# Final gated-embedding stage split into two passes so that the last block's expert gathers overlap it, with new PSUM bank sharing in the transpose helper

A Trainium2 kernel in Tile, reviewed for correctness before it was run.

## The reference

~~~python
import jax, jax.numpy as jnp
from jax import lax
import numpy as np
D_MODEL = 2048
BATCH = 1
SEQ = 512
DEPTH = 1
HEAD_DIM = 128
N_Q_HEADS = 8
N_KV_HEADS = 2
Q_GROUP = N_Q_HEADS // N_KV_HEADS
ATTN_W = N_Q_HEADS * HEAD_DIM
KV_W = N_KV_HEADS * HEAD_DIM
Q_BLOCK = 128
ROPE_AXIS_DIM = HEAD_DIM // 2
ROPE_THETA = 10000.0
GRID_W = 64
CONV_W = D_MODEL // 2
CONV_K = 3
OFF_Q = 0
OFF_K = OFF_Q + ATTN_W
OFF_V = OFF_K + KV_W
OFF_CH = OFF_V + KV_W
OFF_CB = OFF_CH + CONV_W
OFF_CC = OFF_CB + CONV_W
OFF_GA = OFF_CC + CONV_W
OFF_GC = OFF_GA + D_MODEL
W_IN = OFF_GC + D_MODEL
PEER_HEADS = 8
PEER_N_KEYS = 128
PEER_N_EXPERTS = PEER_N_KEYS * PEER_N_KEYS
PEER_DK = 256
PEER_HALF = PEER_DK // 2
PEER_TOPK = 16
PEER_CHUNK = 128
PLE_DIM = 256
EPS = 1e-6
kernel_name = 'hybrid_gqa_shortconv_peer_encoder_block'
def rms_norm(x, g):
    xf = x.astype(jnp.float32)
    y = xf * lax.rsqrt(jnp.mean(xf * xf, axis=-1, keepdims=True) + EPS)
    return (y * g.astype(jnp.float32)).astype(x.dtype)
def axial_rope_tables(S):
    rows = S // GRID_W
    row = jnp.repeat(jnp.arange(rows, dtype=jnp.int32), GRID_W, total_repeat_length=S)
    col = jnp.tile(jnp.arange(GRID_W, dtype=jnp.int32), rows)
    inv = ROPE_THETA ** (-jnp.arange(0, ROPE_AXIS_DIM, 2, dtype=jnp.float32) / ROPE_AXIS_DIM)
    ang_r = row.astype(jnp.float32)[:, None] * inv[None, :]
    ang_c = col.astype(jnp.float32)[:, None] * inv[None, :]
    ang = jnp.concatenate([ang_r, ang_r, ang_c, ang_c], axis=-1)
    return jnp.cos(ang), jnp.sin(ang)
def apply_rope(x, cos, sin):
    xf = x.astype(jnp.float32)
    xs = xf.reshape(*x.shape[:-1], 2, 2, ROPE_AXIS_DIM // 2)
    rot = jnp.stack([-xs[..., 1, :], xs[..., 0, :]], axis=-2).reshape(x.shape)
    return (xf * cos[None, :, None, :] + rot * sin[None, :, None, :]).astype(x.dtype)
def block_attention(q, k, v):
    B, S = q.shape[0], q.shape[1]
    nblk = S // Q_BLOCK
    qb = q.reshape(B, nblk, Q_BLOCK, N_KV_HEADS, Q_GROUP, HEAD_DIM).transpose(1, 0, 3, 4, 2, 5)
    kt = k.transpose(0, 2, 1, 3)
    vt = v.transpose(0, 2, 1, 3)
    scale = HEAD_DIM ** -0.5
    def one_block(qblk):
        s = jnp.einsum('bkgqd,bksd->bkgqs', qblk, kt).astype(jnp.float32) * scale
        pr = jax.nn.softmax(s, axis=-1).astype(vt.dtype)
        return jnp.einsum('bkgqs,bksd->bkgqd', pr, vt)
    o = lax.map(one_block, qb)
    return o.transpose(1, 0, 4, 2, 3, 5).reshape(B, S, ATTN_W)
def short_conv(u, w):
    return lax.conv_general_dilated(
        u, w[:, None, :].astype(u.dtype), window_strides=(1,), padding=((1, 1),),
        dimension_numbers=('NWC', 'WIO', 'NWC'), feature_group_count=u.shape[-1])
def peer(h, w_q, sub_keys, u, v):
    B, S, D = h.shape
    T = B * S
    hc = h.reshape(T // PEER_CHUNK, PEER_CHUNK, D)
    def one_chunk(xc):
        q = (xc @ w_q).reshape(PEER_CHUNK, PEER_HEADS, 2, PEER_HALF)
        s = jnp.einsum('thpc,hpnc->thpn', q, sub_keys).astype(jnp.float32)
        sv, si = lax.top_k(s, PEER_TOPK)
        cand = (sv[:, :, 0, :, None] + sv[:, :, 1, None, :]).reshape(PEER_CHUNK, PEER_HEADS, PEER_TOPK * PEER_TOPK)
        cidx = (si[:, :, 0, :, None] * PEER_N_KEYS + si[:, :, 1, None, :]).reshape(PEER_CHUNK, PEER_HEADS, PEER_TOPK * PEER_TOPK)
        tv, tpos = lax.top_k(cand, PEER_TOPK)
        eidx = jnp.take_along_axis(cidx, tpos, axis=-1)
        gate = jax.nn.softmax(tv, axis=-1).astype(xc.dtype)
        a = jnp.einsum('td,thkd->thk', xc, u[eidx])
        hid = jax.nn.gelu(a, approximate=False) * gate
        return jnp.einsum('thk,thkd->td', hid, v[eidx])
    return lax.map(one_chunk, hc).reshape(B, S, D)
def setup_inputs(seed: int = 0) -> dict:
    key = jax.random.key(seed)
    ks = jax.random.split(key, 20)
    f32 = jnp.float32
    nrm = lambda k, shape, s: jax.random.normal(k, shape, f32) * s
    gain = lambda k, shape: 1.0 + 0.05 * jax.random.normal(k, shape, f32)
    return {
        'x': nrm(ks[0], (BATCH, SEQ, D_MODEL), 1.0),
        'p': nrm(ks[1], (DEPTH, BATCH, SEQ, PLE_DIM), 1.0),
        'g_mix': gain(ks[2], (DEPTH, D_MODEL)),
        'w_in': nrm(ks[3], (DEPTH, D_MODEL, W_IN), D_MODEL ** -0.5),
        'g_q': gain(ks[4], (DEPTH, HEAD_DIM)),
        'g_k': gain(ks[5], (DEPTH, HEAD_DIM)),
        'conv_w': nrm(ks[6], (DEPTH, CONV_K, CONV_W), CONV_K ** -0.5),
        'w_attn_out': nrm(ks[7], (DEPTH, ATTN_W, D_MODEL), ATTN_W ** -0.5),
        'w_conv_out': nrm(ks[8], (DEPTH, CONV_W, D_MODEL), CONV_W ** -0.5),
        'w_out': nrm(ks[9], (DEPTH, D_MODEL, D_MODEL), D_MODEL ** -0.5),
        'g_ffn': gain(ks[10], (DEPTH, D_MODEL)),
        'w_peer_q': nrm(ks[11], (DEPTH, D_MODEL, PEER_HEADS * PEER_DK), D_MODEL ** -0.5),
        'peer_sub_keys': nrm(ks[12], (DEPTH, PEER_HEADS, 2, PEER_N_KEYS, PEER_HALF), PEER_HALF ** -0.5),
        'peer_u': nrm(ks[13], (DEPTH, PEER_N_EXPERTS, D_MODEL), D_MODEL ** -0.5),
        'peer_v': nrm(ks[14], (DEPTH, PEER_N_EXPERTS, D_MODEL), PEER_HEADS ** -0.5),
        'g_ple': gain(ks[15], (DEPTH, D_MODEL)),
        'w_ple': nrm(ks[16], (DEPTH, PLE_DIM, D_MODEL), PLE_DIM ** -0.5),
        'w_ple_gate': nrm(ks[17], (DEPTH, D_MODEL, D_MODEL), D_MODEL ** -0.5),
    }
def reference(x, p, g_mix, w_in, g_q, g_k, conv_w, w_attn_out, w_conv_out, w_out,
              g_ffn, w_peer_q, peer_sub_keys, peer_u, peer_v, g_ple, w_ple, w_ple_gate):
    B, S, _ = x.shape
    cos, sin = axial_rope_tables(S)
    for i in range(DEPTH):
        h = rms_norm(x, g_mix[i])
        z = h @ w_in[i]
        q = z[..., OFF_Q:OFF_K].reshape(B, S, N_Q_HEADS, HEAD_DIM)
        k = z[..., OFF_K:OFF_V].reshape(B, S, N_KV_HEADS, HEAD_DIM)
        v = z[..., OFF_V:OFF_CH].reshape(B, S, N_KV_HEADS, HEAD_DIM)
        c_h = z[..., OFF_CH:OFF_CB]
        c_b = z[..., OFF_CB:OFF_CC]
        c_c = z[..., OFF_CC:OFF_GA]
        gate_a = z[..., OFF_GA:OFF_GC]
        gate_c = z[..., OFF_GC:W_IN]
        q = apply_rope(rms_norm(q, g_q[i]), cos, sin)
        k = apply_rope(rms_norm(k, g_k[i]), cos, sin)
        y_attn = block_attention(q, k, v) @ w_attn_out[i]
        y_conv = (c_b * short_conv(c_c * c_h, conv_w[i])) @ w_conv_out[i]
        merged = jax.nn.sigmoid(gate_a) * y_attn + jax.nn.sigmoid(gate_c) * y_conv
        x = x + merged @ w_out[i]
        x = x + peer(rms_norm(x, g_ffn[i]), w_peer_q[i], peer_sub_keys[i], peer_u[i], peer_v[i])
        x = x + (p[i] @ w_ple[i]) * jax.nn.sigmoid(rms_norm(x, g_ple[i]) @ w_ple_gate[i])
    return x
_drawn_inputs = setup_inputs
def setup_inputs(seed=0):
    import zlib
    import numpy as np
    out = dict(_drawn_inputs(seed))
    spreads = {}
    factors = {'g_q': 8.0, 'g_k': 7.56, 'g_ple': 6.606}
    for name, (base, spread) in spreads.items():
        noise = np.random.default_rng([zlib.crc32(name.encode()), seed]).standard_normal(out[name].shape)
        drawn = base * np.exp(spread * noise) if base else spread * noise
        out[name] = __import__('jax').numpy.asarray(drawn.astype(out[name].dtype))
    for name, factor in factors.items():
        out[name] = (out[name] * factor).astype(out[name].dtype)
    return out
~~~

## The kernel before

This version passed the check below.

Parts that the change does not touch are left out, as marked.

~~~python
from contextlib import ExitStack
import numpy as np
import concourse.bass as bass
import concourse.tile as tile
from concourse import mybir
from concourse._compat import with_exitstack
F32 = mybir.dt.float32
F32R = mybir.dt.float32r
BF16 = mybir.dt.bfloat16
I32 = mybir.dt.int32
U32 = mybir.dt.uint32
AF = mybir.ActivationFunctionType
ALU = mybir.AluOpType
AX = mybir.AxisListType
P = 128
D = 2048
S = 512
NB = S // P
KC = D // P
HD = 128
NQ, NKV = 8, 2
ATTN_W = 1024
KV_W = 256
CONV_W = 1024
OFF_CH = ATTN_W + 2 * KV_W
OFF_CB = OFF_CH + CONV_W
OFF_CC = OFF_CB + CONV_W
OFF_GA = OFF_CC + CONV_W
OFF_GC = OFF_GA + D
W_IN = OFF_GC + D
PH = 8
TOPK = 16
PLE = 256
EPS = 1e-6
GRID_W = 64
NE = 16384
KKY = 2
WSG = 1
BGQ = 2.2
WSR = 8
BGA = 1.0
BGE = 0
LA = 24
BGV = 1.5
WSP = 8
WS0 = 4
BGF = 1.6
EV0 = 2
BG0 = 1.2
BGU = 1.5
BG1 = 2.2
BG2 = 1.5
BGD = 1.7
STEP = 2.45
VB = 7
WSH = 8
LAGC = 8
AHEAD = 3
NACT = 1
NROWS = 4
@with_exitstack
def block_kernel(ctx: ExitStack, tc: tile.TileContext, a, out):
    nc = tc.nc
    ctx.enter_context(tc.manual_schedule())
    def pool(name, bufs=1, **kw):
        return tc.tile_pool(name=name, bufs=bufs, **kw)
    cp = ctx.enter_context(pool("const"))
    wp = ctx.enter_context(pool("wts", side="right"))
    dp = ctx.enter_context(pool("dram", space=bass.MemoryType.DRAM))
    pp = ctx.enter_context(pool("psum", space=bass.MemoryType.PSUM))
    LOW, HIGH = ("b0", "b1", "b2", "b3"), ("b4", "b5", "b6", "b7")
    highs = ExitStack()
    high = [highs.enter_context(pool("psum_high", space=bass.MemoryType.PSUM))]
    every = [LOW + HIGH]
    banks_used = {}
    def bank(name, group=None):
        group = group or every[0]
        i = banks_used[group] = banks_used.get(group, -1) + 1
        tag = group[i % len(group)]
        return (pp if tag in LOW else high[0]).tile([P, 512], F32, name=name, tag=tag, bufs=1)
    class Stream:
        def __init__(self):
            self.items, self.loaded, self.parts, self.halves = [], 0, [], []
            self.used, self.share, self.turn = 0, 0, 0
        def add(self, w, k0, kn, n0, nn, raw=False, tile_of=None):
            self.items.append((w, k0, kn, n0, nn, raw, tile_of))
        def load(self, n=4):
            while self.loaded < len(self.items):
                w, k0, kn, n0, nn, raw, tile_of = self.items[self.loaded]
                if self.loaded >= self.used + getattr(tile_of, "depth", n):
                    break
                t = tile_of() if tile_of else wp.tile([P, kn * nn], F32, name="wraw", tag="wraw", bufs=4)
                src = w(k0, kn, n0, nn)
                if len(src.shape) == 4:
                    nc.sync.dma_start(t.rearrange("p (g k n) -> p g k n", g=src.shape[1], n=nn), src)
                else:
                    nc.sync.dma_start(t.rearrange("p (k n) -> p k n", k=kn), src)
                t = t.rearrange("p (k n) -> p k n", k=kn)
                kp = kn if raw else 512 // nn
                first = len(self.parts)
                for k in range(0, kn, kp):
                    self.parts.append((t[:, k:k + kp, :], raw))
                self.halves.append((first, kp, kn))
                self.loaded += 1
        def split(self, upto):
            for i in range(getattr(self, "done", 0), min(upto + 1, len(self.parts))):
                t, raw = self.parts[i]
                if not raw:
                    sh = [P, t.shape[1], t.shape[2]]
                    h = wp.tile(sh, F32R, name="wh", tag="wh", bufs=4)
                    l = wp.tile(sh, F32R, name="wl", tag="wl", bufs=4)
                    nc.scalar.activation(h, t, AF.Copy)
                    self.turn = self.turn % 8 + self.share
                    (nc.gpsimd if self.turn >= 8 else nc.vector).tensor_sub(l, t, h.bitcast(F32))
                    self.parts[i] = ((h, l), raw)
                self.done = i + 1
        def next(self):
            self.load()
            first, kp, kn = self.halves[self.used]
            self.used += 1
            self.load()
            stream = self
            class Piece:
                def __getitem__(self, j):
                    i = first + j // kp
                    stream.split(i + AHEAD)
                    t, raw = stream.parts[i]
# ... lines 128 to 131 left out
    class Ring:
# ... lines 133 to 135 left out
        def __call__(self):
            i = self.i % (4 + 2 * NROWS)
            self.i += 1
            if i < 4:
                return wp.tile([P, 1024], F32, name="wraw", tag="wraw", bufs=4)
            if i % 2 == 0:
                self.t = rows("wring")
            return self.t[:, i % 2 * 1024:(i % 2 + 1) * 1024]
    def laid(name, kn0, nn0, off=0):
        w = a[name]
        def piece(k0, kn, n0, nn):
            j, n = k0 // kn0, kn // kn0
            assert nn == nn0 and (n0 - off) % nn == 0 and n * kn0 == kn and j * kn0 == k0
            i = (n0 - off) // nn
            if n == 1:
# ... lines 151 to 153 left out
    ring = Ring()
    ws = Stream()
    wi = laid("w_in_qkv", 2, 512)
    wic = laid("w_in_conv", 8, P, OFF_CH)
    wif = laid("w_in_gates", 4, 256, OFF_GA)
    w_ao, w_co = laid("w_attn_out", 4, 256), laid("w_conv_out", 4, 256)
    w_o, w_pq = laid("w_out", 2, 512), laid("w_peer_q", 4, 256)
    w_pg, w_pl = laid("w_ple_gate", 2, 512), laid("w_ple", 2, 512)
    def cols_f(w, kt, n0, raw=False, tile_of=None):
        for k0 in range(0, kt, 4):
            ws.add(w, k0, 4, n0, 256, raw, tile_of)
    def cols_t(w, kt, n0):
        for k0 in range(0, kt, 2):
            ws.add(w, k0, 2, n0, 512)
    for first in (True, False):
        for n in range(3 if first else 2):
            cols_t(wi, KC, n * 512)
        for c in range(8):
            for off in (OFF_CH, OFF_CC, OFF_CB):
                for k0 in (0, 8):
                    ws.add(wic, k0, 8, off + P * c, P, first, ring if first else None)
        for p_ in range(8):
            r = ring if first else None
            cols_f(wif, KC, OFF_GA + 256 * p_, False, r)
            cols_f(wif, KC, OFF_GC + 256 * p_, False, r)
            cols_f(w_ao, 8, 256 * p_, False, r)
            cols_f(w_co, 8, 256 * p_, False, r)
        for n in range(4):
            cols_t(w_o, KC, n * 512)
        for h in range(PH):
            cols_f(w_pq, KC, 256 * h, first)
    def mm3(ps, ah, al, bh, bl, first, last):
        nc.tensor.matmul(ps, ah, bh, start=first, stop=False)
        nc.tensor.matmul(ps, ah, bl, start=False, stop=False)
        nc.tensor.matmul(ps, al, bh, start=False, stop=last)
    ident = cp.tile([P, P], F32, name="ident")
    nc.gpsimd.memset(ident, 0.0)
    nc.gpsimd.affine_select(out=ident, in_=ident, compare_op=ALU.not_equal, fill=1.0, base=0,
                            pattern=[[-1, P]], channel_multiplier=1)
    def bcast(src, n):
        return bass.AP(tensor=src.tensor, offset=src.offset, ap=[[0, P], [1, n]])
    def rstd_of(ss, n, scale, dst, tmp_pool, nm):
        v = tmp_pool.tile([P, n], F32, name=nm + "v", tag="nt_v")
        r = tmp_pool.tile([P, n], F32, name=nm + "r", tag="nt_r")
        q = tmp_pool.tile([P, n], F32, name=nm + "q", tag="nt_q")
        nc.vector.tensor_scalar(v, ss, scale, EPS, op0=ALU.mult, op1=ALU.add)
        nc.scalar.activation(r, v, AF.Sqrt)
        nc.vector.reciprocal(r, r)
        nc.vector.tensor_mul(q, r, r)
        nc.vector.tensor_mul(q, q, v)
        nc.vector.tensor_scalar(q, q, -0.5, 1.5, op0=ALU.mult, op1=ALU.add)
        nc.vector.tensor_mul(dst, r, q)
    sm = ctx.enter_context(pool("small"))
    def transposed(src, hT, lT, b, nm):
        get = src if callable(src) else lambda q4: src[:, q4 * 512:(q4 + 1) * 512]
        ahead = [get(0), get(1)]
        late = []
        for q4 in range(4):
            s_ = ahead.pop(0)
            ps = bank(nm, LOW + HIGH[:2])
            for j in range(4):
                nc.tensor.transpose(ps[:, j * P:(j + 1) * P], s_[:, j * P:(j + 1) * P], ident)
            if q4 + 2 < 4:
                ahead.append(get(q4 + 2))
            pv = ps.rearrange("p (j t) -> p j t", t=P)
            hs = hT[:, q4 * 4:q4 * 4 + 4, b * P:(b + 1) * P]
            nc.scalar.activation(hs, pv, AF.Copy)
            late.append((lT[:, q4 * 4:q4 * 4 + 4, b * P:(b + 1) * P], pv, hs))
            if q4:
                l, p0_, h0_ = late.pop(0)
                nc.vector.tensor_sub(l, p0_, h0_.bitcast(F32))
        l, p0_, h0_ = late.pop(0)
        nc.vector.tensor_sub(l, p0_, h0_.bitcast(F32))
    def turner(srcs, gain, tile_of, group=None, keep=None):
        scaled = {}
        def scale(q4):
            if q4 < 4:
                cs_ = slice(q4 * 512, (q4 + 1) * 512)
                for i, (x, r, dst, b) in enumerate(srcs):
                    t = scaled[q4, i] = tile_of()
                    nc.vector.scalar_tensor_tensor(t, x[:, cs_], r, gain[:, cs_], op0=ALU.mult, op1=ALU.mult)
                    if keep is not None and i == 0:
                        nc.scalar.activation(keep[:, cs_], t, AF.Copy)
        def turn(q4):
            if q4 < 4:
                pss = []
                for i in range(len(srcs)):
                    t = scaled.pop((q4, i))
                    ps = bank("tq", group)
                    for j in range(4):
                        nc.tensor.transpose(ps[:, j * P:(j + 1) * P], t[:, j * P:(j + 1) * P], ident)
                    pss.append(ps)
                scale(q4 + 2)
                for (x, r, dst, b), ps in zip(srcs, pss):
                    pv = ps.rearrange("p (j t) -> p j t", t=P)
                    d = [y[:, q4 * 4:q4 * 4 + 4, b * P:(b + 1) * P] for y in dst]
                    nc.scalar.activation(d[0], pv, AF.Copy)
                    if len(d) > 1:
                        nc.vector.tensor_sub(d[1], pv, d[0].bitcast(F32))
        scale(0)
        scale(1)
        turn(0)
        return turn
    xv = a["x"][0].rearrange("(b p) d -> b p d", p=P)
    TB = 2 * P
    TR = S - P
    u_t, v_t = a["peer_u"][0], a["peer_v"][0]
    gd = dp.tile([16, P, P, 16], F32, name="gd")
    gad = dp.tile([LA - LAGC, P, TB], F32, name="gad")
    x1d = dp.tile([2, P, D], F32, name="x1d")
    x2d = dp.tile([P, D], F32, name="x2d")
    idxA, gateA, dots, rsA, gp, x2A = {}, {}, {}, {}, [], {}
    def block_tiles(p_, b):
        idxA[b] = p_.tile([P, P], I32, name=f"idx{b}")
        gateA[b] = p_.tile([P, P], F32, name=f"gateA{b}")
        dots[b] = p_.tile([P, P], F32, name=f"dots{b}")
    def rows(nm="rows"):
        return rp.tile([P, D], F32, name=nm, tag="rows", bufs=NROWS)
    tbufs = [4]
    def tmp(shape, dt=F32, nm="t1"):
        return lt.tile([P] + shape, dt, name=nm, tag="t1", bufs=tbufs[0])
    def tA_pair():
        return [lta.tile([P, KC, P], F32R, name="tA" + s, tag="tA" + s) for s in "HL"]
    ssq = sm.tile([P, 4, 4], F32, name="ssq3")
    def square(x, acc):
        junk = sm.tile([P, 512], BF16, name="junk")
        nc.scalar.activation(junk, x, AF.Square, accum_out=acc)
    class Bg:
        def __init__(self):
            self.gens, self.ahead, self.out, self.credit = [], [], 0, 0.0
        def add(self, g):
            self.gens.append(g)
        def fill(self):
            while self.gens:
                s = getattr(self, "held", None) or next(self.gens[0], None)
                self.held = None
                if s is None:
                    self.gens.pop(0)
                elif self.out + s[0] > NROWS:
                    self.held = s
                    return
                else:
                    s[2]()
                    self.ahead.append(s)
                    self.out += s[0]
        def settle(self):
            while self.ahead:
                self.step(False)
        def step(self, fill=True):
            if fill:
                self.fill()
            if not self.ahead:
                return False
            s = self.ahead.pop(0)
            s[3]()
            self.out -= s[0]
            self.credit -= s[1]
            return True
        def __call__(self, us):
            self.credit = min(self.credit + us, 30.0)
            while self.credit > 0 and self.step():
                pass
        def drain(self):
            while self.step():
                pass
    bg = Bg()
    def gather(dst, src, ix):
        nc.gpsimd.indirect_dma_start(out=dst, out_offset=None, in_=src,
                                     in_offset=bass.IndirectOffsetOnAxis(ap=ix, axis=0))
    def u_steps(b, h):
        if b and h == 0:
            g = []
            def issue_h2():
                g.extend([rows("gffn1"), rows("x1")])
                nc.gpsimd.dma_start(g[0], bcast(a["g_ffn"], D))
                nc.gpsimd.dma_start(g[1], x1d[1])
            def consume_h2():
                for q in range(4):
                    cs_ = slice(q * 512, (q + 1) * 512)
                    nc.vector.scalar_tensor_tensor(gp[0][:, cs_], g[1][:, cs_], rsA[b], g[0][:, cs_],
                                                   op0=ALU.mult, op1=ALU.mult)
            yield 2, 2.8, issue_h2, consume_h2
        for k in range(h * TOPK, (h + 1) * TOPK):
            t = []
            def issue(k=k, t=t):
                t.append(rows())
                gather(t[0], u_t, idxA[b][:, k:k + 1])
            def consume(k=k, t=t):
# ... lines 342 to 344 left out
    def v_steps(b):
# ... lines 346 to 348 left out
        for k in range(P):
            t = []
            def issue(k=k, t=t):
                t.append(rows())
                gather(t[0], v_t, idxA[b][:, k:k + 1])
            def consume(k=k, t=t):
# ... lines 355 to 362 left out
        def issue_x():
            x.append(rows("x2"))
            nc.gpsimd.dma_start(x[0], x1d[b])
        def consume_x():
            for q in range(4):
                cs_ = slice(q * 512, (q + 1) * 512)
                nc.vector.tensor_add(x[0][:, cs_], gp[0][:, cs_], x[0][:, cs_])
                square(x[0][:, cs_], ssq[:, 2 + b, q:q + 1])
            if b:
                x2A[b] = x[0]
            else:
                nc.sync.dma_start(x2d, x[0])
        yield 1, 2.8, issue_x, consume_x
    def w_out(srcs, xts, us):
        nb = len(xts)
        ssn = sm.tile([P, nb, 4], F32, name="ssn", tag="ssn")
        for n in range(4):
            pss = [bank("wo") for _ in range(nb)]
            ns = slice(n * 512, (n + 1) * 512)
            for kt in range(8):
                w = ws.next()
                for j in range(2):
                    k = kt * 2 + j
                    for i, (h, l, t0) in enumerate(srcs):
                        mm3(pss[i], h[:, k, t0:t0 + P], l[:, k, t0:t0 + P], w[j][0], w[j][1],
                            k == 0, k == KC - 1)
                bg(us)
            for i in range(nb):
                nc.vector.tensor_add(xts[i][:, ns], pss[i], xts[i][:, ns])
                sq = tmp([512], BF16, "sq1")
                nc.scalar.activation(sq, xts[i][:, ns], AF.Square, accum_out=ssn[:, i, n:n + 1])
        ssr = sm.tile([P, nb], F32, name="ssr", tag="ssr")
        rs1 = sm.tile([P, nb], F32, name="rs1", tag="rs1")
# ... lines 396 to 401 left out
    io16 = cp.tile([P, TOPK], BF16, name="io16")
    nc.gpsimd.iota(io16, pattern=[[1, TOPK]], base=0, channel_multiplier=0,
                   allow_small_or_imprecise_dtypes=True)
    io128 = cp.tile([P, P], F32, name="io128")
# ... lines 406 to 421 left out
    class Sel:
        def __init__(self, nb):
            self.nb = nb
            self.tv = lt.tile([P, nb, PH, TOPK], F32, name="tv", tag="tv")
            self.ij = [lt.tile([P, nb, P], F32, name=f"ij{s}", tag=f"ij{s}") for s in range(2)]
            self.gate = lt.tile([P, nb, P], F32, name="gate", tag="gate")
        def head(self, h, hp):
            nb, tv = self.nb, self.tv
            def t_(shape, dt, n, bufs=1):
                return lt.tile([P, nb] + shape, dt, name=n, tag=n, bufs=bufs)
# ... lines 432 to 441 left out
            z2 = lt.tile([P, nb, 100], F32, name="z2", tag="z")
# ... lines 443 to 474 left out
        def finish(self):
# ... lines 476 to 481 left out
            gs = lt.tile([P, nb * PH], F32, name="gs", tag="gs")
# ... lines 483 to 485 left out
    def scores(h, psA, psB, sel, blk):
        qA = tmp([256], nm="qa")
        nc.scalar.activation(qA, psA[:, :256], AF.Copy)
        hp = lt.tile([P, sel.nb, 2, P], F32, name="hp", tag="hp", bufs=2)
        if psB:
            qB = lt.tile([P, 2, TB], F32, name="qb", tag="h2B", bufs=6)
# ... lines 492 to 519 left out
        bg.add(u_steps(blk, h))
    def peer_q(tA, tB, sel, blk, us, before=None):
        run = []
        def advance():
# ... lines 524 to 562 left out
    hR = [actp.tile([P, KC, TR], F32R, name="hR" + s) for s in "HL"]
# ... lines 564 to 567 left out
    HW_ = P + 2
    x1_0 = fp.tile([P, D], F32, name="x1_0")
    h0 = [fp.tile([P, KC, P], F32R, name="h0" + s) for s in "HL"]
    conv0 = [fp.tile([P, 8, P], F32R, name="conv0" + s) for s in "HL"]
    attn0 = [fp.tile([P, 8, P], F32R, name="attn0" + s) for s in "HL"]
    kT = ap_.tile([P, NKV, S], F32, name="kT")
    vsb = ap_.tile([P, NB, KV_W], F32, name="vsb")
    cosT = ap_.tile([P, NB, HD], F32, name="cosT")
    sinT = ap_.tile([P, NB, HD], F32, name="sinT")
    gqk = ap_.tile([P, 2, HD], F32, name="gqk")
    cwT = ap_.tile([P, 24], F32, name="cwT")
    halo = ap_.tile([P, 8], F32, name="halo")
    def h_of(b):
        return (h0, 0) if b == 0 else (hR, (b - 1) * P)
    def tokens_by_512(blocks, us=0, also=None, group=None):
        pss = [bank("qkv", group) for _ in blocks]
        for kt in range(8):
# ... lines 585 to 594 left out
    with pool("p0", side="right") as p0:
        gmix = p0.tile([P, D], F32, name="gmix")
        xs = [x1_0] + [rows("x0") for _ in range(NB - 1)]
        for b in range(NB):
            if b:
                nc.sync.dma_start(xs[b], xv[b])
            else:
# ... lines 602 to 604 left out
                warm = sm.tile([P, 1], F32, name="warm", tag="rs0", bufs=4)
# ... lines 606 to 615 left out
        crow = p0.tile([24, P], F32, name="crow")
        nc.sync.dma_start(crow, a["conv_w"][0].rearrange("k (c p) -> (k c) p", p=P))
        def rms_x(b):
            sq = p0.tile([P, D], BF16, name="sq0")
            ss = sm.tile([P, 2], F32, name="ss0", bufs=2)
            rs = sm.tile([P, 1], F32, name="rs0", bufs=4)
# ... lines 622 to 660 left out
    h0f = h0fs.enter_context(pool("h0f", side="right")).tile([P, KC, HW_], F32, name="h0f")
# ... lines 662 to 665 left out
    def norm_rope(qp, x, nb, nh, b0, gi):
        n = nb * nh
        ss = sm.tile([P, n], F32, name="ssq", tag="ssq")
        rs = sm.tile([P, n], F32, name="rsq", tag="rsq")
        xf = x.rearrange("p b h d -> p (b h d)")
        x3 = x.rearrange("p b h d -> p (b h) d")
        r = qp.tile([P, nb, nh, HD], F32, name="rot", tag="t1")
# ... lines 673 to 689 left out
        yield
    def turned(parts, dst):
        ps = bank("qkt", att_banks[0])
        n = len(parts)
# ... lines 694 to 698 left out
    def att_steps(qT, nq):
        with pool("soft", side="right") as sp:
            PT, prev, avq = {}, [], []
            def finish(h, b, pr):
# ... lines 703 to 705 left out
                if b == 0:
                    PT[h] = sp.tile([P, 4, nq * P], F32, name="PT", bufs=2)
# ... lines 708 to 718 left out
            for h in range(NQ):
                for b in range(nq):
# ... lines 721 to 724 left out
                    mx = sm.tile([P, 1], F32, name="mx", bufs=2)
                    sum_ = sm.tile([P, 1], F32, name="sum", bufs=2)
                    pr = sp.tile([P, S], F32, name="pr", bufs=3)
# ... lines 728 to 740 left out
            yield
    def conv_bank(tiles, x, nt, nm, us):
        ps = bank(nm, conv_banks[0])[:, :nt]
        for k0 in (0, 8):
# ... lines 745 to 754 left out
    def conv_steps(x, nt, out_, us):
        no = out_[0].shape[2]
        with pool("cv") as cv:
            for c in range(8):
                got = []
                yield from conv_bank(got, x, nt, "ch", us)
                u = cv.tile([P, nt], F32, name="chs", bufs=2)
# ... lines 762 to 764 left out
                o = cv.tile([P, no], F32, name="cvo", bufs=2)
# ... lines 766 to 779 left out
                nc.vector.tensor_sub(out_[1][:, c, :], o, out_[0][:, c, :].bitcast(F32))
    def side_by_side(main, other, every, us):
        live = True
        for i, _ in enumerate(main):
# ... lines 784 to 788 left out
    def att0():
        with pool("qk0", side="right") as qp:
            qk = qp.tile([P, 1, NQ, HD], F32, name="qk")
            kk = qp.tile([P, NB, NKV, HD], F32, name="kk")
# ... lines 793 to 810 left out
    qT0 = fp.tile([P, NQ, P], F32, name="qT0")
# ... lines 812 to 814 left out
    h0fs.close()
    def attn_parts(qT, dst):
        for c in range(0, NQ, 2):
            nc.scalar.activation(dst[0][:, c:c + 2, :], qT[:, c:c + 2, :], AF.Copy)
# ... lines 819 to 862 left out
    gp.append(gps.enter_context(pool("psum_rows", space=bass.MemoryType.PSUM)).tile([P, D], F32, name="gp"))
    tA = [lt.tile([P, KC, P], F32, name="tA", tag="tAH")]
    turn = turner([(x1_0, rs[:, 0:1], tA, 0)], gffn, lambda: lt.tile([P, 512], F32, name="h2T", bufs=3),
# ... lines 866 to 880 left out
    convR = [mp.tile([P, 8, TR], F32R, name="convR" + s) for s in "HL"]
    qts = ExitStack()
    qT = qts.enter_context(pool("qT", side="right")).tile([P, NQ, TR], F32, name="qT")
    def att_rest():
        with pool("qk", side="right") as qp:
            qk = qp.tile([P, NB - 1, NQ, HD], F32, name="qk")
# ... lines 887 to 904 left out
    attnR = [mb.tile([P, NQ, TR], F32R, name="attnR" + s) for s in "HL"]
# ... lines 906 to 910 left out
    mrg = mrs.enter_context(pool("mrg", side="right")).tile([P, KC, TR], F32, name="mrg")
    with pool("mix2") as m2:
        for p_ in range(8):
            sg = {}
            for nm, xh, xl, kt in (("ga", hH, hL, KC), ("gc", hH, hL, KC), ("ya", attnH, attnL, 8),
# ... lines 916 to 926 left out
                for n in range(2):
# ... lines 928 to 931 left out
                    elif nm == "gc":
                        sg["gc", n] = m2.tile([P, TR], F32, name="sgc", bufs=2)
# ... lines 934 to 944 left out
    accB = [ac.tile([P, D], F32, name=f"accB{b}") for b in range(2)]
    block_tiles(ac, 1)
    ring = ac.tile([P, 9, TB], F32, name="ring")
    mns = ExitStack()
    mn = mns.enter_context(pool("main"))
    picks = mn.tile([P, 4, TB], F32, name="picks")
    pickT = [picks[:, i, :] for i in range(4)]
    def tB_pair():
        return [mn.tile([P, KC, TB], F32R, name="tB" + s, tag="tB" + s) for s in "HL"]
    lts = ExitStack()
    lta = lts.enter_context(pool("tA"))
    x1_1 = lta.tile([P, D], F32, name="x1_1")
# ... lines 957 to 970 left out
    keysT = load_keys(lt.tile([P, D], F32, name="keysT", tag="k8"))
# ... lines 972 to 975 left out
    turn = turner([(accB[0], rs[:, 1:2], tB, 0), (accB[1], rs[:, 2:3], tB, 1), (x1_1, rs[:, 0:1], tA, 0)], gffn,
                  lambda: lt.tile([P, 512], F32, name="h2B", tag="h2B", bufs=6))
# ... lines 978 to 983 left out
    def prepare():
# ... lines 985 to 998 left out
        def one_hots(t0):
            oj = dn.tile([P, 4, P], F32, name="oj", tag="vraw", bufs=4)
            oi = dn.tile([P, 4, P], F32, name="oi", tag="vh" if t0 % 8 else "vl", bufs=VB)
# ... lines 1002 to 1014 left out
        for tg in range(16):
            st = dn.tile([P, P, 16], F32, name="Gst", tag="G", bufs=2)
# ... lines 1017 to 1029 left out
    NCH = NE // P
    LAG = LAGC
    uq, ga, hidp, gt = {}, {}, {}, {}
    uraw, vraw, vspl = {}, {}, {}
    def load_u(c):
        for s in range(2):
            t = wp.tile([P, D // 2], F32, name="uraw", tag="wraw", bufs=4)
            nc.sync.dma_start(t, a["peer_u_cols"][c, :, s * 1024:(s + 1) * 1024])
            uraw[c, s] = t.rearrange("p (k e) -> p k e", e=P)
    def load_v(p_, q):
        t = dn.tile([P, 2, 512], F32, name="vraw", tag="vraw", bufs=4)
        nc.sync.dma_start(t, a["peer_v_tiles"][p_, q].rearrange("p (c d) -> p c d", c=2))
        vraw[p_, q] = t
    def split_v(p_, q, parts):
        t = vraw[p_, q]
        for i in parts:
            h = dn.tile([P, 512], F32R, name="vh", tag="vh", bufs=VB)
            l = dn.tile([P, 512], F32R, name="vl", tag="vl", bufs=VB)
# ... lines 1048 to 1050 left out
    def load_G(g8):
        t = dn.tile([P, 16, 8, 16], F32, name="G", tag="G", bufs=2)
# ... lines 1053 to 1055 left out
    def split_u(c, q):
        t = uraw[c, q // 2][:, q % 2 * 4:q % 2 * 4 + 4, :]
        h = wp.tile([P, 4, P], F32R, name="uh", tag="wh", bufs=4)
        l = wp.tile([P, 4, P], F32R, name="ul", tag="wl", bufs=4)
        nc.scalar.activation(h, t, AF.Copy)
        (nc.gpsimd if q == 3 or (c < LA and q == 1) else nc.vector).tensor_sub(l, t, h.bitcast(F32))
        uq[c, q] = (h, l)
    def A(c, q, ps):
        h, l = uq.pop((c, q))
        for j in range(4):
            k = q * 4 + j
            mm3(ps, h[:, j, :], l[:, j, :], tB[0][:, k, :], tB[1][:, k, :], k == 0, k == KC - 1)
    def hid_of(c):
        i = c % 2
        if i == 0:
            hidp[c // 2] = [dn.tile([P, 2, TB], F32R, name="hid" + s, tag="hid" + s, bufs=4) for s in "HL"]
        h, l = hidp[c // 2]
        g = gt[c // 8][:, :, c % 8, :]
        if c < SP:
            t = picks[:, c % 4, :]
        else:
            t = ga.pop(c)
        nc.vector.tensor_mul(t.rearrange("p (g t) -> p g t", t=16), t.rearrange("p (g t) -> p g t", t=16), g)
        nc.scalar.activation(h[:, i, :], t, AF.Copy)
        nc.vector.tensor_sub(l[:, i, :], t, h[:, i, :].bitcast(F32))
        if 0 < c < SP - 3:
            load_ga(c + 3)
    def load_ga(c):
        nc.sync.dma_start(picks[:, c % 4, :], gad[c])
    def V(r, q, tb):
        ps = bank("o", ("b2", "b3"))
        ts_ = slice(tb * P, (tb + 1) * P)
        for c in range(4):
            h, l = hidp[2 * r + c // 2]
            i = c % 2
            vh, vl = vspl[2 * r + c // 2, q, i]
            mm3(ps, h[:, i, ts_], l[:, i, ts_], vh, vl, c == 0, c == 3)
        if tb:
            for c in range(4):
                del vspl[2 * r + c // 2, q, c % 2]
        add_up()
        full.append((q, tb, ps, r == NCH // 4 - 1))
    full = []
    sums = []
    def add_up():
        while sums:
            square(*sums.pop(0))
        while full:
            q, tb, v, last = full.pop()
            o = accB[tb][:, q * 512:(q + 1) * 512]
            nc.vector.tensor_add(o, v, o)
            if last:
                sums.append((o, ssq[:, tb, q:q + 1]))
    vq = [(2 * r + s, q) for r in range(NCH // 4) for q in range(4) for s in range(2)]
    vi = [0, 0]
    def v_load(n):
        for _ in range(n):
            if vi[0] < len(vq):
                load_v(*vq[vi[0]])
                vi[0] += 1
    def v_split(parts=(0, 1)):
        if vi[1] < len(vq):
            split_v(*vq[vi[1]], parts)
            if 1 in parts:
                del vraw[vq[vi[1]]]
                vi[1] += 1
    prep = prepare()
    only = [False]
    SP = LA - LAG
    def v_step(n):
        d = n // 2
        if n % 2 == 0:
            g = (d + 10) // 8
            if d % 8 == 6 and 1 < g < NCH // 8:
                load_G(g)
            for i in {0: (), 1: (d + 3,), 2: (d + 3,), 3: (d + 3, d + 4)}[d % 4]:
# ... lines 1132 to 1139 left out
    for q in range(4):
        split_u(0, q)
        next(prep, None)
    pa, dve = None, 0.0
    for c in range(NCH + LAG):
        if c + 1 < NCH:
            load_u(c + 1)
        if c < NCH:
            pa = bank("a", ("b0", "b1"))[:, :TB]
        if c == LA - 5:
            for _ in prep:
# ... lines 1151 to 1159 left out
        if c == LA - 1:
            only[0] = True
            v_split()
            v_load(1)
            v_split()
        if c == LA:
            for i in range(4):
                hid_of(i)
            for n in range(2 * SP):
                v_step(n)
                bg(BGV)
        only[0] = c >= NCH or c == LA - 1
        if c == NCH + LAG - 2:
            gple = ring[:, :8, :].rearrange("p c t -> p (c t)")
            nc.sync.dma_start(gple, bcast(a["g_ple"], D))
        for q in range(4):
            if c < NCH:
                A(c, q, pa)
            if c + 1 < NCH:
                split_u(c + 1, q)
            if c < LA:
                dve += BGD
                while dve > 0:
                    dve -= next(prep, 100.0)
            if q % 2 == 1 and c >= LA:
                v_step(2 * (c - LAG) + q // 2)
            bg((BG0 if c < LA - 5 else BG0 / 3) if c < LA else BGU if c < NCH else BGV / 2)
        if c < NCH:
            t = ring[:, c % 9, :]
            nc.scalar.activation(t, pa, AF.Gelu)
            if c < SP:
                nc.scalar.dma_start(gad[c], t)
            else:
                ga[c] = t
    add_up()
    add_up()
    bg.drain()
    x2A[0] = rows("x2")
    nc.sync.dma_start(x2A[0], x2d)
    dns.close()
    mns.close()
    gps.close()
    high[0] = ctx.enter_context(pool("psum_last", space=bass.MemoryType.PSUM))
    ws = Stream()
    for n in range(4):
        cols_t(w_pg, KC, n * 512)
        cols_t(w_pl, 2, n * 512)
    ov = out[0].rearrange("(b p) d -> b p d", p=P)
    ws.share = WSP
    lp = ctx.enter_context(pool("ple"))
    x2 = [x2A[0], x2A[1]] + accB
    ws.load()
    pT = [lp.tile([P, 2, S], F32R, name=nm) for nm in ("pTH", "pTL")]
    praw = lp.tile([P, 2, S], F32, name="praw")
    nc.sync.dma_start(praw, a["p_cols"].rearrange("p (j t) -> p j t", t=S))
    nc.scalar.activation(pT[0], praw, AF.Copy)
    nc.gpsimd.tensor_sub(pT[1], praw, pT[0].bitcast(F32))
    def embed(blocks, ws, kn, ssq):
        nb = len(blocks)
        zH, zL = (lp.tile([P, KC, S], F32R, name=nm, tag=nm) for nm in ("zH", "zL"))
        ss = sm.tile([P, nb], F32, name="ss3", tag="ss3")
        rs = sm.tile([P, nb], F32, name="rs3", tag="rs3")
        nc.vector.reduce_sum(ss, ssq, axis=AX.X)
        rstd_of(ss, nb, 1.0 / D, rs, sm, "n3")
        turn = turner([(x2[b], rs[:, i:i + 1], (zH, zL), i) for i, b in enumerate(blocks)], gple,
                      lambda: lp.tile([P, 512], F32, name="h3", bufs=9), HIGH)
        for n in range(4):
            ns = slice(n * 512, (n + 1) * 512)
            gts = [bank("gt", LOW) for _ in blocks]
            for k0 in range(0, KC, kn):
                if n == 0 and k0 % 4 == 0:
                    turn(k0 // 4 + 1)
                w = ws.next()
                for j in range(kn):
                    k = k0 + j
                    for i in range(nb):
                        bs = slice(i * P, (i + 1) * P)
                        mm3(gts[i], zH[:, k, bs], zL[:, k, bs], *w[j], k == 0, k == KC - 1)
            pw = [bank("pw", HIGH) for _ in blocks]
            w = ws.next()
            for j in range(2):
                for i, b in enumerate(blocks):
                    bs = slice(b * P, (b + 1) * P)
                    mm3(pw[i], pT[0][:, j, bs], pT[1][:, j, bs], w[j][0], w[j][1], j == 0, j == 1)
            for i, b in enumerate(blocks):
                sg = lp.tile([P, 512], F32, name="sg3", bufs=3)
                nc.scalar.activation(sg, gts[i], AF.Sigmoid)
                nc.vector.tensor_mul(sg, pw[i], sg)
                nc.vector.tensor_add(x2[b][:, ns], x2[b][:, ns], sg)
                nc.sync.dma_start(ov[b][:, ns], x2[b][:, ns])
    embed([2, 3, 0, 1], ws, 2, ssq)
_INS = ["x", "p", "g_mix", "w_in", "g_q", "g_k", "conv_w", "w_attn_out", "w_conv_out", "w_out",
        "g_ffn", "w_peer_q", "peer_sub_keys", "peer_u", "peer_v", "g_ple", "w_ple", "w_ple_gate"]
_FLAT = {"g_mix", "g_q", "g_k", "g_ffn", "g_ple"}
_PIECES = {"w_attn_out": (4, 256), "w_conv_out": (4, 256), "w_out": (2, 512), "w_peer_q": (4, 256),
           "w_ple": (2, 512), "w_ple_gate": (2, 512)}
def rope_tables():
    half = HD // 2
    pos = np.arange(S)
    inv = (np.float32(10000.0) ** (-np.arange(0, half, 2, dtype=np.float32) / np.float32(half))).astype(np.float32)
    row = (pos // GRID_W).astype(np.float32)[:, None] * inv[None, :]
    col = (pos % GRID_W).astype(np.float32)[:, None] * inv[None, :]
    ang = np.concatenate([row, row, col, col], axis=-1).astype(np.float32)
    sign = np.where((np.arange(HD) // 32) % 2 == 0, -1.0, 1.0).astype(np.float32)
    return np.cos(ang).astype(np.float32), (np.sin(ang) * sign).astype(np.float32)
def columns_first(u):
    u = np.asarray(u).reshape(NE // P, P, KC, P)
    return np.ascontiguousarray(u.transpose(0, 3, 2, 1)).reshape(NE // P, P, D)
def pieces(w, kn, nn):
    w = np.asarray(w)
    k, n = w.shape
    w = w.reshape(k // (kn * P), kn, P, n // nn, nn)
    return np.ascontiguousarray(w.transpose(3, 0, 2, 1, 4)).reshape(n // nn, k // (kn * P), P, kn * nn)
def kernel(**inputs):
    import concourse.bacc as _bacc
    from concourse.bass_utils import run_bass_kernel_spmd as _run
    nc = _bacc.Bacc("TRN2", target_bir_lowering=False, num_devices=1)
    arrays, aps = {}, {}
    def give(name, v):
        v = np.ascontiguousarray(v)
        arrays[f"in_{name}_dram"] = v
        aps[name] = nc.dram_tensor(f"in_{name}_dram", v.shape, mybir.dt.from_np(v.dtype),
# ... lines 1282 to 1284 left out
    for name in _INS:
# ... lines 1286 to 1291 left out
        elif name == "p":
            give("p_cols", pieces(np.asarray(inputs[name])[0, 0].T, 2, S)[0, 0])
        elif name == "peer_sub_keys":
            keys = np.asarray(inputs[name])[0].reshape(2 * PH, P, P)
# ... lines 1296 to 1303 left out
    out = nc.dram_tensor("out_dram", (1, S, D), F32, kind="ExternalOutput").ap()
# ... lines 1305 to 1309 left out
~~~

## The change

The last stage used to wait for all background expert work to drain before it handled the four token blocks together. It now runs blocks 2, 3 and 0 first, using only the four low PSUM banks, while block 1's value gathers keep accumulating in the four high banks. It then drains the background work, takes the high banks back and runs block 1 alone. The transpose helper gains early eviction so that it can work through a single bank, and the embedding products are computed first and kept in SBUF (first pass) or in the high banks (second pass).

~~~diff
--- before.py
+++ after.py
@@ -46,9 +46,11 @@
 WS0 = 4
 BGF = 1.6
 EV0 = 2
 BG0 = 1.2
-BGU = 1.5
+BGU = 1.25
+BGP = 2.1
+WSL = 0
 BG1 = 2.2
 BG2 = 1.5
 BGD = 1.7
 STEP = 2.45
@@ -236,21 +238,27 @@
                         nc.scalar.activation(keep[:, cs_], t, AF.Copy)
         def turn(q4):
             if q4 < 4:
                 pss = []
-                for i in range(len(srcs)):
-                    t = scaled.pop((q4, i))
-                    ps = bank("tq", group)
-                    for j in range(4):
-                        nc.tensor.transpose(ps[:, j * P:(j + 1) * P], t[:, j * P:(j + 1) * P], ident)
-                    pss.append(ps)
-                scale(q4 + 2)
-                for (x, r, dst, b), ps in zip(srcs, pss):
+                def evict():
+                    (x, r, dst, b), ps = pss.pop(0)
                     pv = ps.rearrange("p (j t) -> p j t", t=P)
                     d = [y[:, q4 * 4:q4 * 4 + 4, b * P:(b + 1) * P] for y in dst]
                     nc.scalar.activation(d[0], pv, AF.Copy)
                     if len(d) > 1:
                         nc.vector.tensor_sub(d[1], pv, d[0].bitcast(F32))
+                banks = group(q4) if callable(group) else group
+                for i, src in enumerate(srcs):
+                    if banks and len(pss) == len(banks):
+                        evict()
+                    t = scaled.pop((q4, i))
+                    ps = bank("tq", banks)
+                    for j in range(4):
+                        nc.tensor.transpose(ps[:, j * P:(j + 1) * P], t[:, j * P:(j + 1) * P], ident)
+                    pss.append((src, ps))
+                scale(q4 + 2)
+                while pss:
+                    evict()
         scale(0)
         scale(1)
         turn(0)
         return turn
@@ -1192,63 +1200,80 @@
             else:
                 ga[c] = t
     add_up()
     add_up()
-    bg.drain()
-    x2A[0] = rows("x2")
-    nc.sync.dma_start(x2A[0], x2d)
     dns.close()
     mns.close()
-    gps.close()
-    high[0] = ctx.enter_context(pool("psum_last", space=bass.MemoryType.PSUM))
     ws = Stream()
-    for n in range(4):
-        cols_t(w_pg, KC, n * 512)
-        cols_t(w_pl, 2, n * 512)
+    for first in (True, False):
+        for n in range(4):
+            cols_t(w_pl, 2, n * 512)
+        for n in range(4):
+            cols_t(w_pg, KC, n * 512)
     ov = out[0].rearrange("(b p) d -> b p d", p=P)
     ws.share = WSP
     lp = ctx.enter_context(pool("ple"))
-    x2 = [x2A[0], x2A[1]] + accB
     ws.load()
+    x2 = [lp.tile([P, D], F32, name="x2_0"), None] + accB
+    nc.sync.dma_start(x2[0], x2d)
     pT = [lp.tile([P, 2, S], F32R, name=nm) for nm in ("pTH", "pTL")]
-    praw = lp.tile([P, 2, S], F32, name="praw")
-    nc.sync.dma_start(praw, a["p_cols"].rearrange("p (j t) -> p j t", t=S))
-    nc.scalar.activation(pT[0], praw, AF.Copy)
-    nc.gpsimd.tensor_sub(pT[1], praw, pT[0].bitcast(F32))
-    def embed(blocks, ws, kn, ssq):
+    for j in range(2):
+        praw = lp.tile([P, 512], F32, name="praw", tag="h3", bufs=6)
+        nc.sync.dma_start(praw, a["p_cols"][:, j * S:(j + 1) * S])
+        nc.scalar.activation(pT[0][:, j], praw, AF.Copy)
+        nc.gpsimd.tensor_sub(pT[1][:, j], praw, pT[0][:, j].bitcast(F32))
+    def embed(blocks, ssq, turns, us):
         nb = len(blocks)
-        zH, zL = (lp.tile([P, KC, S], F32R, name=nm, tag=nm) for nm in ("zH", "zL"))
+        zH, zL = (lp.tile([P, KC, nb * P], F32R, name=nm, tag=nm) for nm in ("zH", "zL"))
         ss = sm.tile([P, nb], F32, name="ss3", tag="ss3")
         rs = sm.tile([P, nb], F32, name="rs3", tag="rs3")
         nc.vector.reduce_sum(ss, ssq, axis=AX.X)
         rstd_of(ss, nb, 1.0 / D, rs, sm, "n3")
+        pws = []
+        if nb > 1:
+            kept = lp.tile([P, nb, D], F32, name="kept")
+        for n in range(4):
+            w = ws.next()
+            ps = [bank("pw", LOW if nb > 1 else HIGH) for _ in blocks]
+            for j in range(2):
+                for i, b in enumerate(blocks):
+                    bs = slice(b * P, (b + 1) * P)
+                    mm3(ps[i], pT[0][:, j, bs], pT[1][:, j, bs], w[j][0], w[j][1], j == 0, j == 1)
+            if nb > 1:
+                pws.append([kept[:, i, n * 512:(n + 1) * 512] for i in range(nb)])
+                for i in range(nb):
+                    nc.scalar.activation(pws[n][i], ps[i], AF.Copy)
+            else:
+                pws.append(ps)
+            bg(2 * us)
         turn = turner([(x2[b], rs[:, i:i + 1], (zH, zL), i) for i, b in enumerate(blocks)], gple,
-                      lambda: lp.tile([P, 512], F32, name="h3", bufs=9), HIGH)
+                      lambda: lp.tile([P, 512], F32, name="h3", tag="h3", bufs=6), turns)
         for n in range(4):
             ns = slice(n * 512, (n + 1) * 512)
-            gts = [bank("gt", LOW) for _ in blocks]
-            for k0 in range(0, KC, kn):
+            gts = [bank("gt", LOW[:nb] if nb > 1 and n == 0 else LOW) for _ in blocks]
+            for k0 in range(0, KC, 2):
                 if n == 0 and k0 % 4 == 0:
                     turn(k0 // 4 + 1)
                 w = ws.next()
-                for j in range(kn):
+                for j in range(2):
                     k = k0 + j
                     for i in range(nb):
                         bs = slice(i * P, (i + 1) * P)
                         mm3(gts[i], zH[:, k, bs], zL[:, k, bs], *w[j], k == 0, k == KC - 1)
-            pw = [bank("pw", HIGH) for _ in blocks]
-            w = ws.next()
-            for j in range(2):
-                for i, b in enumerate(blocks):
-                    bs = slice(b * P, (b + 1) * P)
-                    mm3(pw[i], pT[0][:, j, bs], pT[1][:, j, bs], w[j][0], w[j][1], j == 0, j == 1)
+                bg(us)
             for i, b in enumerate(blocks):
-                sg = lp.tile([P, 512], F32, name="sg3", bufs=3)
+                sg = lp.tile([P, 512], F32, name="sg3", bufs=2)
                 nc.scalar.activation(sg, gts[i], AF.Sigmoid)
-                nc.vector.tensor_mul(sg, pw[i], sg)
+                nc.vector.tensor_mul(sg, pws[n][i], sg)
                 nc.vector.tensor_add(x2[b][:, ns], x2[b][:, ns], sg)
                 nc.sync.dma_start(ov[b][:, ns], x2[b][:, ns])
-    embed([2, 3, 0, 1], ws, 2, ssq)
+    embed([2, 3, 0], ssq[:, :3], lambda q4: LOW[3:] if q4 else LOW, BGP)
+    bg.drain()
+    gps.close()
+    high[0] = ctx.enter_context(pool("psum_last", space=bass.MemoryType.PSUM))
+    x2[1] = x2A[1]
+    ws.share = WSL
+    embed([1], ssq[:, 3:], LOW, 0)
 _INS = ["x", "p", "g_mix", "w_in", "g_q", "g_k", "conv_w", "w_attn_out", "w_conv_out", "w_out",
         "g_ffn", "w_peer_q", "peer_sub_keys", "peer_u", "peer_v", "g_ple", "w_ple", "w_ple_gate"]
 _FLAT = {"g_mix", "g_q", "g_k", "g_ffn", "g_ple"}
 _PIECES = {"w_attn_out": (4, 256), "w_conv_out": (4, 256), "w_out": (2, 512), "w_peer_q": (4, 256),
~~~

## The check

The check is the build for the chip, then a run in the instruction-level simulator with its race detector on. The run must end, and the outputs must be finite and agree with the reference within bounds. The ways it can end:

A. it passes
B. a data race: two accesses to the same memory (SBUF, PSUM or DRAM) that nothing orders, a PSUM bank conflict among them
C. a semaphore race: a wait that different increments can meet, or an increment or clear that is not ordered with a wait and can change what the wait sees
D. deadlock or hang: instructions wait on each other for ever, whether the build finds the cycle, the simulator stops, or the run times out
E. NaN or inf turns up in an output or on the way
F. wrong values: finite, but they differ from the reference by more than the check allows
G. a read of memory that was never written or still holds another tile's data, or an access out of bounds
H. the build refuses the kernel: no space, an operand or instruction that the hardware rules do not allow, or a check of the builder such as low-precision accumulation
I. the chip stops the program with an error

## The review, before the run

**Block 0's result before pass one.** This place deserves the least trust. `nc.sync.dma_start(x2[0], x2d)` and `ssq[:, :3]` need block 0's `consume_x` to have been emitted, and `bg.drain()` no longer precedes them.
- `Bg` takes its generators first in, first out, so block 0's last step lies at least 129 value steps before the end of the queue, with block 1's query steps in between if they are queued after it.
- Lowering `BGU` from 1.5 to 1.25 removes 104·4·0.25 = 104 us of credit. At roughly 2.45 us per step that leaves about 42 more steps pending.
- For `x2d` to be unwritten, the old version would have had to leave almost 90 steps, over 200 us, to its drain. The tuning makes that implausible.

**Background after `dns.close()` and `mns.close()`.** The visible parts of the steps touch `rows` (pool `rp`), `idxA`, `gp` and `ssq`. Block 1's index, gate and dot tiles come from `ac`, which stays open. `v_steps` is shared with block 0, whose steps should start before `dn` exists. The omitted consume lines are a small residual risk.

**High banks.** `gp` holds four banks until `gps.close()`. In pass one, `pw` uses `LOW`, gates use `LOW[:3]` or `LOW`, and transposes use `LOW` or `LOW[3:]`, so no HIGH tile is requested from the closed pool. `psum_last` opens only after the drain.

**Low banks in pass one.**
- Each `pw` group takes three banks and is copied to `kept` before the next group.
- `turn(0)` takes three banks and evicts all of them before the first gate matmul.
- Gates for n=0 then hold b0, b1 and b2.
- `turn(1)` to `turn(3)` use b3 alone. `if banks and len(pss) == len(banks): evict()` puts the ScalarE copy and VectorE subtract before the next transpose group, so the single slot is always released by earlier code.
- Later gate groups reuse banks after the sigmoids of the previous n.

**Low and high banks in pass two.**
- Four `pw` tiles take four consecutive HIGH tags, all distinct.
- If `turn(0)` uses bank x, the n=0 gate takes x+1 and the later turns take x+2, x+3 and x. The open accumulation is never overwritten.

**Helper for earlier callers.** With `group=None` the order is unchanged: all transposes, `scale(q4 + 2)`, then evictions. The tuple unpacking in `evict` matches `pss.append((src, ps))`.

**h3 slots.** `scale(0)` and `scale(1)` fill six slots. `scale(2)` comes after the three transposes that free the first three. The two `praw` tiles are finished earlier in program order.

**Weight stream.** Each pass adds 4 `w_pl` items and 32 `w_pg` items, and consumes 4 plus 4·8 in the same order. There are two parts per item and a look-ahead of 3 against four `wh`/`wl` slots, so the slot needed belongs to an already used part. With `WSL = 0` the subtract goes to VectorE.

**Row slots.** `x2[0]` has moved to `lp`. Only block 1's final row tile stays live in `rp`, and nothing is issued after it, so `NROWS` = 4 holds.

**SBUF.** Per partition, `lp` holds 8 (`x2_0`) + 8 (`pT`) + 12 (`h3`) + 48 (`zH`, `zL`) + 24 (`kept`) + 4 (`sg3`) = 104 KB, against 100 KB before. The closed pools free at least 36 KB (`mn`) and 76 KB (`dn`), 112 KB in all, so it fits.

**Indices and layouts.**
- `ssq` rows 0, 1 and 2 match blocks 2, 3 and 0; row 3 is block 1, read after the drain.
- `pT` is indexed by block and `zH` by position.
- `p_cols[:, j*S:(j+1)*S]` equals the old `(j t)` view.
- `scale(3)` is emitted inside `turn(1)`, before any in-place update of `x2[b]`.

**Numerics.** `kept` is an F32 copy of PSUM and the sums are unchanged. In pass two `tensor_mul(sg, pws[n][i], sg)` reads one PSUM operand, which keeps to the one-PSUM-input rule of the Trainium skill's PSUM page.

**Deadlock.** Gathers wait for row consumption, and weight subtracts queue behind gathers on GpSimd. Every such wait points backwards in program order.

Chances: A 87%, B 2%, C 1%, D 3%, E 1%, F 2%, G 2%, H 2%, I 0%.
Forecast: A

## The result

The version passed the check. It also gave the right result on a Trainium2 chip.

## An earlier try

An earlier version of this change deadlocked:

~~~text
DeadlockException: Deadlock detected!
Tile tq_34200 (needed by I-34201, InstMatmult from kernel.py::246) is waiting for a slot of tag 'b3' of pool 'psum' (bufs=1); all of that tag's slots are held by tq_34195.
Tile h3_34212 (needed by I-34213, InstTensorScalarPtr from kernel.py::236) is waiting for a slot of tag 'h3' (without tag= or offset=, a tile's tag is its name) of pool 'ple' (bufs=6); all of that tag's slots are held by h3_34185, h3_34187, h3_34189, h3_34191, h3_34193, h3_34210.
Tile wraw_34285 (needed by I-34286, InstDMACopy from kernel.py::99) is waiting for a slot of tag 'wraw' (without tag= or offset=, a tile's tag is its name) of pool 'wts' (bufs=4); all of that tag's slots are held by wraw_34056, wraw_34100, wraw_34144, wraw_34252.
If the tiles on a line above must be live at the same time, raise bufs= for their tag or give some of them another tag.
  line 1324, in kernel: with tile.TileContext(nc) as tc:
~~~

From that version to this one:

~~~diff
--- before.py
+++ after.py
@@ -233,31 +233,37 @@
                 cs_ = slice(q4 * 512, (q4 + 1) * 512)
                 for i, (x, r, dst, b) in enumerate(srcs):
                     t = scaled[q4, i] = tile_of()
                     nc.vector.scalar_tensor_tensor(t, x[:, cs_], r, gain[:, cs_], op0=ALU.mult, op1=ALU.mult)
                     if keep is not None and i == 0:
                         nc.scalar.activation(keep[:, cs_], t, AF.Copy)
         def turn(q4):
             if q4 < 4:
                 pss = []
-                for i in range(len(srcs)):
-                    t = scaled.pop((q4, i))
-                    ps = bank("tq", group)
-                    for j in range(4):
-                        nc.tensor.transpose(ps[:, j * P:(j + 1) * P], t[:, j * P:(j + 1) * P], ident)
-                    pss.append(ps)
-                scale(q4 + 2)
-                for (x, r, dst, b), ps in zip(srcs, pss):
+                def evict():
+                    (x, r, dst, b), ps = pss.pop(0)
                     pv = ps.rearrange("p (j t) -> p j t", t=P)
                     d = [y[:, q4 * 4:q4 * 4 + 4, b * P:(b + 1) * P] for y in dst]
                     nc.scalar.activation(d[0], pv, AF.Copy)
                     if len(d) > 1:
                         nc.vector.tensor_sub(d[1], pv, d[0].bitcast(F32))
+                banks = group(q4) if callable(group) else group
+                for i, src in enumerate(srcs):
+                    if banks and len(pss) == len(banks):
+                        evict()
+                    t = scaled.pop((q4, i))
+                    ps = bank("tq", banks)
+                    for j in range(4):
+                        nc.tensor.transpose(ps[:, j * P:(j + 1) * P], t[:, j * P:(j + 1) * P], ident)
+                    pss.append((src, ps))
+                scale(q4 + 2)
+                while pss:
+                    evict()
         scale(0)
         scale(1)
         turn(0)
         return turn
     xv = a["x"][0].rearrange("(b p) d -> b p d", p=P)
     TB = 2 * P
     TR = S - P
     u_t, v_t = a["peer_u"][0], a["peer_v"][0]
     gd = dp.tile([16, P, P, 16], F32, name="gd")
@@ -1254,19 +1260,19 @@
                         bs = slice(i * P, (i + 1) * P)
                         mm3(gts[i], zH[:, k, bs], zL[:, k, bs], *w[j], k == 0, k == KC - 1)
                 bg(us)
             for i, b in enumerate(blocks):
                 sg = lp.tile([P, 512], F32, name="sg3", bufs=2)
                 nc.scalar.activation(sg, gts[i], AF.Sigmoid)
                 nc.vector.tensor_mul(sg, pws[n][i], sg)
                 nc.vector.tensor_add(x2[b][:, ns], x2[b][:, ns], sg)
                 nc.sync.dma_start(ov[b][:, ns], x2[b][:, ns])
-    embed([2, 3, 0], ssq[:, :3], LOW[3:], BGP)
+    embed([2, 3, 0], ssq[:, :3], lambda q4: LOW[3:] if q4 else LOW, BGP)
     bg.drain()
     gps.close()
     high[0] = ctx.enter_context(pool("psum_last", space=bass.MemoryType.PSUM))
     x2[1] = x2A[1]
     ws.share = WSL
     embed([1], ssq[:, 3:], LOW, 0)
 _INS = ["x", "p", "g_mix", "w_in", "g_q", "g_k", "conv_w", "w_attn_out", "w_conv_out", "w_out",
         "g_ffn", "w_peer_q", "peer_sub_keys", "peer_u", "peer_v", "g_ple", "w_ple", "w_ple_gate"]
 _FLAT = {"g_mix", "g_q", "g_k", "g_ffn", "g_ple"}
~~~

## Which parts matter

Each of these was run through the same check:

- the change without its part at lines 253 to 1206 (from `scale(0)`) of the kernel before: was refused by the build ("IndexError: list index out of range /   line 1322, in kernel: block_kernel(tc, aps, out) /   line 1266, in block_kernel: embed([1], ssq[:, 3:], LOW, 0)")

## Why

**Transposes through one bank.** This is where the earlier try deadlocked. It passed `LOW[3:]`, only `b3`, for all of pass one, and `turn` wrote all three transpose tiles before evicting any.

The tile numbers count out to `turn(0)`. Each `h3` tile plus its one instruction takes two numbers, and each `tq` tile plus four transposes takes five. After `h3_34193` come `tq_34195`, `tq_34200` and a third at 34205, and then `scale(2)` starts with `h3_34210`.

In code order:
- The holder `tq_34195` is written on trip i=0, and the waiter `tq_34200` on trip i=1.
- `scale(2)` follows, with `h3_34212` as its second tile.
- The evictions that release `tq_34195` come last.

So `tq_34200` waits for `tq_34195`. The latter's `tensor_sub` stands behind `h3_34212` in VectorE's code order. `h3_34212` in turn needs an `h3` slot that `tq_34200`'s transposes would free, since `h3_34185` is among the holders. The `wraw` wait has a higher number and reads as a consequence of this stall.

The passing version breaks the circle in two places:
- `lambda q4: LOW[3:] if q4 else LOW` gives `turn(0)` four banks for its three tiles.
- For later turns, `if banks and len(pss) == len(banks):` calls `evict()` before the next tile on `b3`. The copy and subtract then precede the waiting transpose in the code. `scale(q4 + 2)` still follows all three transposes.

Testing `>` instead of `==` would make each eviction one tile later, so in `turn(1)` the second tile's `tensor_sub` would again stand behind `scale(q4 + 2)`, whose third tile needs the third transpose (not run). No run separates the two repairs. By the code, the lambda alone would leave `turn(1)` with the same circle.

**Gates beside the turns.** `LOW[:nb] if nb > 1 and n == 0 else LOW` keeps the n=0 accumulations on `b0` to `b2` while `turn(1)` to `turn(3)` use `b3`. With plain `LOW`, three consecutive tags include `b3` for three of the four possible starting points. `turn(1)` is emitted before the first gate matmul, so `turn(2)` would then wait for a gate whose last matmul comes later in the code (not run).

One open accumulation group at a time per bank and quadrant also matters for values. The Trainium skill's PSUM page says that a starting matmul clears the written bits of its whole bank in the quadrants it touches.

**Pass two.** If `turn(0)` takes `LOW` index x, the gate takes x+1 and the later turns take x+2, x+3 and x. The open gate is skipped.

**Weight stream.** Each pass uses 4 `w_pl` items and 4·8 `w_pg` items, 36 in all. `for first in (True, False):` lists 72. Without the part that includes this loop, the list holds 36, pass one uses them all, and the build stops with `IndexError` at `embed([1], ssq[:, 3:], LOW, 0)`. That run decides only that the second listing is needed. It says nothing of the drain or bank moves in the same part.

**High banks.** `gp` fills four banks until `gps.close()`, which now follows `bg.drain()`. Pass one keeps `pw` in `LOW` and copies it to `kept`, so it requests no HIGH tile.

**Block 0's data.** `nc.sync.dma_start(x2[0], x2d)` needs block 0's `consume_x` earlier in the code, since the drain no longer comes first. The credits are Python numbers, so this order is fixed at build. The simulator fills unwritten memory with NaN and the outputs were finite and correct, which points to the order holding. The margin, in steps or microseconds, cannot be worked out because several step costs are in lines left out. A change to `BGU` or `BGV` could use it up (not run).

**Block 1's data.** `x2[1] = x2A[1]` and `ssq[:, 3:]` come after the drain. Pass one's block list never touches index 1.

## On a chip

This version also gave the right result on a Trainium2 chip, as the result states, though nothing shown gives its speed there. In general a simulator pass leaves the chip's own handling of PSUM bank sharing to be tried: the Trainium skill's PSUM page says the hardware does not arbitrate when two engines meet in one bank and quadrant, but raises an error and may return wrong data.

## The review in hindsight

The forecast was right. The deciding step was the reading of the single-bank turns: "puts the ScalarE copy and VectorE subtract before the next transpose group, so the single slot is always released by earlier code". The earlier try failed exactly where that order was missing. The stream count, "4 `w_pl` items and 32 `w_pg` items", is borne out by the run that ended in `IndexError` once the second listing was gone.

The general test it applied, "Every such wait points backwards in program order", is also the right one. In the deadlocked try, the reads that would release `tq_34195` pointed forwards.

One real weakness is how block 0's order was closed. "The tuning makes that implausible" is an estimate, resting on about 2.45 us per step. The value steps' costs cannot be read in the lines shown. The review did name this as the place of least trust, and the passing result agrees with the estimate without giving the margin.

## What to carry to other kernels

When a helper is moved to fewer PSUM banks, count the tiles it writes before its first eviction. With more tiles than banks, check that the eviction comes before the next write in the code, and before anything on the evicting engine that itself waits for that write. When a stage is split into passes over one weight stream, count the items listed against the calls that take them, for all passes together.
